# A change to a kernel

A Trainium2 kernel in raw Bass. Each change is traced through the code before it is run; then its result is given, and at the end why.

## The inputs

From the reference program:

~~~python
D_MODEL = 1024
BATCH = 1
SEQ = 1024
DEPTH = 1
DEC_BATCH = 8
DEC_SEQ = 1
PAST_LEN = 4096
PAGE_SIZE = 128
SWA_CONFIGS = ((128, 1), (512, 4), (2048, 16))
N_SWA_GROUPS = 3
SWA_HEADS = 8
SWA_HEAD_DIM = 64
SWA_WIDTH = N_SWA_GROUPS * SWA_HEADS * SWA_HEAD_DIM
SWA_OUT = SWA_HEADS * SWA_HEAD_DIM
SWA_BLOCK = 128
DN_HEADS = 8
DN_DK = 128
DN_DV = 128
DN_CONV = 4
DN_CONV_DIM = DN_HEADS * (2 * DN_DK + DN_DV)
DN_CHUNK = 64
N_EXPERT_GROUPS = 4
EXPERTS_PER_GROUP = 8
N_EXPERTS = N_EXPERT_GROUPS * EXPERTS_PER_GROUP
TOP_K_IN_GROUP = 2
D_EXPERT = 512
MOE_BLOCK = 128
EPS = 1e-6
IN_SIZES = (SWA_WIDTH, SWA_WIDTH, SWA_WIDTH, DN_CONV_DIM, DN_HEADS, DN_HEADS, DN_HEADS * DN_DV, D_MODEL, D_MODEL)
IN_WIDTH = 3 * SWA_WIDTH + DN_CONV_DIM + 2 * DN_HEADS + DN_HEADS * DN_DV + 2 * D_MODEL
kernel_name = "dilated_swa_gdn_hmoe_step"
~~~

The reference program's inputs, by name, type and shape:

~~~text
x_prompt: float32 [1, 1024, 1024]
x_sample: float32 [8, 1, 1024]
cache_swa0_kv: float32 [1, 8, 128, 2, 8, 64]
cache_swa1_kv: float32 [1, 8, 512, 2, 8, 64]
cache_swa2_kv: float32 [1, 8, 2048, 2, 8, 64]
state_dn_conv: float32 [1, 8, 3, 3072]
state_dn_S: float32 [1, 8, 8, 128, 128]
ln1_g: float32 [1, 1024]
w_in: float32 [1, 1024, 10768]
q_norm_g: float32 [1, 3, 64]
k_norm_g: float32 [1, 3, 64]
dn_conv_w: float32 [1, 4, 3072]
dn_a_log: float32 [1, 8]
dn_dt_bias: float32 [1, 8]
dn_norm_g: float32 [1, 128]
w_out_a: float32 [1, 512, 1024]
w_out_b: float32 [1, 1024, 1024]
w_o: float32 [1, 1024, 1024]
ln2_g: float32 [1, 1024]
w_rg: float32 [1, 1024, 4]
b_rg: float32 [1, 4]
w_re: float32 [1, 1024, 32]
b_re: float32 [1, 32]
w_e_gate: float32 [1, 32, 1024, 512]
w_e_up: float32 [1, 32, 1024, 512]
w_e_down: float32 [1, 32, 512, 1024]
~~~

## The kernel

This version passes the check below. Parts that the changes do not touch are left out, as marked.

~~~python
from contextlib import ExitStack
import concourse.bass as bass
from concourse import mybir
F32 = mybir.dt.float32
BF16 = mybir.dt.bfloat16
I32 = mybir.dt.int32
U32 = mybir.dt.uint32
ALU = mybir.AluOpType
ACT = mybir.ActivationFunctionType
AX = mybir.AxisListType
P = 128
D = 1024
KD = D // P
SEQ = 1024
NB = 8
TOK = SEQ + NB
NT = SEQ // P
EPS = 1e-6
NG, NH, E = 3, 8, 64
HW = NH * E
SWA = ((128, 1), (512, 4), (2048, 16))
# ... lines 22 to 28 left out
OROW = HW + 2 * NH
NEG = -1.0e30
NE, NGE, EPG = 32, 4, 8
# ... lines 32 to 43 left out
def bcast(ap, shape):
    return ap.to_broadcast(shape)
# ... lines 46 to 59 left out
def weight_plan():
    plan = []
    for g in range(NG):
        plan += [("q", g), ("k", g), ("v", g)]
    plan += [("dn", h) for h in range(DNH)]
    for kind in ("ga", "gb", "wb", "wo"):
        plan += [(kind, 0), (kind, 1)]
# ... lines 67 to 71 left out
def load_chunk(sp, m, n):
    kind, i = m.plan[n]
    slot = m.ring[:, SLOTS[n], :]
    before = [j for j in range(n) if SLOTS[j] == SLOTS[n]]
    if before and before[-1] in m.last_use:
        sp.wait_ge(*m.last_use[before[-1]])
    if kind in "qkv":
        c = {"q": COL_Q, "k": COL_K, "v": COL_V}[kind] + i * HW
        parts = [(slot.rearrange("p (k n) -> p k n", k=KD), m.w_in_v[:, :, c:c + HW])]
    elif kind == "dn":
# ... lines 82 to 84 left out
    elif kind in ("ga", "gb"):
        c = (COL_GA if kind == "ga" else COL_GB) + i * 512
        parts = [(slot.rearrange("p (k n) -> p k n", k=KD), m.w_in_v[:, :, c:c + 512])]
    elif kind == "wb":
# ... lines 89 to 93 left out
    for dst, src in parts:
        sp.dma_start(dst, src).then_inc(m.w_landed[SLOTS[n]], 16)
def chunk(pe, m, kind, i):
    n = m.plan.index((kind, i))
    pe.wait_ge(m.w_landed[SLOTS[n]], 16 * sum(dmas_of(m.plan, j) for j in range(n + 1) if SLOTS[j] == SLOTS[n]))
    return m.ring[:, SLOTS[n], :]
def stage_constants(nc, m):
    with nc.Block() as block:
        @block.sync
        def _(sp):
            for dst, src in m.small_loads:
                sp.dma_start(dst, src).then_inc(m.small_landed, 16)
            sp.wait_ge(m.small_landed, 16 * len(m.small_loads))
        @block.gpsimd
        def _(pool):
            step = Chain(pool, m.pool_step)
            nc.gpsimd.iota(m.odd, pattern=[[1, P]], base=0, channel_multiplier=1).then_inc(m.iota_ready, 1)
            for ap, value in ((m.ident, 0.0), (m.ones, 1.0), (m.minus_half, -0.5)):
                step(nc.gpsimd.memset(ap, value))
            step(nc.gpsimd.affine_select(out=m.ident, in_=m.ident, compare_op=ALU.not_equal, fill=1.0, base=0,
                                         pattern=[[-1, P]], channel_multiplier=1))
            step(nc.gpsimd.tensor_copy(m.ident_b, m.ident))
# ... lines 116 to 122 left out
def semaphore(nc, m, name):
    m.taken.append(nc.alloc_semaphore(name))
    return m.taken[-1]
def semaphores(nc, m, stage, names):
    return {x: semaphore(nc, m, f"{stage}_{x}") for x in names.split()}
def build_masks(nc, m, pool):
    step = Chain(pool, m.mask_step)
    step(nc.gpsimd.memset(m.scratch_mask, 0.0))
    yield
    step(nc.gpsimd.tensor_scalar(m.qk_gain[:, 0], m.qk_gain[:, 0], float(E) ** -0.5, None, ALU.mult))
    yield
    step(nc.gpsimd.affine_select(out=m.triu, in_=m.ones, compare_op=ALU.is_ge, fill=0.0, base=0,
                                 pattern=[[1, P]], channel_multiplier=-1))
    yield
    step(nc.gpsimd.memset(m.pick_row, 0.0))
    yield
    step(nc.gpsimd.affine_select(out=m.pick_row, in_=m.pick_row, compare_op=ALU.not_equal, fill=1.0, base=0,
                                 pattern=[[-1, NB], [0, P]], channel_multiplier=1))
    yield
    step(nc.gpsimd.memset(m.pick_col, 0.0))
    yield
    step(nc.gpsimd.affine_select(out=m.pick_col, in_=m.pick_col, compare_op=ALU.not_equal, fill=1.0, base=0,
                                 pattern=[[-1, NB], [1, NB]], channel_multiplier=0))
    yield
    step(nc.gpsimd.affine_select(out=m.scratch_mask[:, 0:P], in_=m.scratch_mask[:, 0:P],
                                 compare_op=ALU.is_ge, fill=NEG, base=0,
                                 pattern=[[1, P]], channel_multiplier=-1))
    yield
    step(nc.gpsimd.affine_select(out=m.scratch_mask[:, P:2 * P], in_=m.scratch_mask[:, P:2 * P],
                                 compare_op=ALU.is_ge, fill=NEG, base=0,
                                 pattern=[[-1, P]], channel_multiplier=1))
    yield
    step(nc.gpsimd.tensor_copy(m.mask_band, m.scratch_mask))
    yield
    step(nc.gpsimd.tensor_tensor(m.mask_pair, m.scratch_mask[:, P:2 * P], m.odd_f, ALU.add))
    yield
    step(nc.gpsimd.memset(m.scratch_mask, 0.0))
    yield
    step(nc.gpsimd.affine_select(out=m.scratch_mask[:, 0:P], in_=m.scratch_mask[:, 0:P],
                                 compare_op=ALU.is_ge, fill=NEG, base=0,
                                 pattern=[[1, P]], channel_multiplier=-1))
    yield
    step(nc.gpsimd.tensor_copy(m.mask_decay, m.scratch_mask[:, 0:P]))
def stage_norm1(nc, m):
    tiles = [(t, P) for t in range(NT)] + [(NT, NB)]
    XB = 4
    with ExitStack() as ctx:
        xs = ctx.enter_context(nc.sbuf_tensor("n1_x", [P, XB, D], F32))
        hs = ctx.enter_context(nc.sbuf_tensor("n1_h", [P, 2, D], F32))
        junk = ctx.enter_context(nc.sbuf_tensor("n1_junk", [P, D], F32))
        ssq = ctx.enter_context(nc.sbuf_tensor("n1_ssq", [P, 2, 3], F32))
        hps = ctx.enter_context(nc.psum_tensor("n1_hps", [P, 2, KD, P], F32))
        x_landed = [semaphore(nc, m, f"n1_x_landed{i}") for i in range(XB)]
        squares_summed, rstd_ready, normed, turned, written, rstd_step = (
            semaphore(nc, m, f"n1_{x}") for x in
            ("squares_summed", "rstd_ready", "normed", "turned", "written", "rstd_step"))
        with nc.Block() as block:
            @block.sync
            def _(sp):
                for t, n in tiles:
                    if t >= XB:
                        sp.wait_ge(normed, t - XB + 1)
                    src = m.x_prompt[t * P:(t + 1) * P, :] if t < NT else m.x_sample
                    sp.dma_start(xs[0:n, t % XB, :], src).then_inc(x_landed[t % XB], 16)
# ... lines 187 to 228 left out
            def _(pe):
                for t, n in tiles:
# ... lines 231 to 233 left out
                    for k in range(KD):
                        last = nc.tensor.transpose(hps[:, t % 2, k, 0:n], hs[0:n, t % 2, k::KD], m.ident[0:n, 0:n])
                    last.then_inc(turned, 1)
def stage_attention(nc, m):
    jobs = [(g, t) for g in range(NG) for t in range(NT + 1)]
    prompt = [j for j in jobs if j[1] < NT]
    number = {j: n for n, j in enumerate(prompt)}
    def rows(t):
        return P if t < NT else NB
    def has_prev(g, t):
        return (g == 0 and t > 0) or (g == 1 and t % 2 == 1)
    with ExitStack() as ctx:
        def sb(name, shape, dt=F32):
            return ctx.enter_context(nc.sbuf_tensor("at_" + name, shape, dt))[:]
        qn = sb("qn", [P, HW])
        sq = sb("sq", [P, 2, HW])
        stat = sb("stat", [P, 2, 3, NH])
        kv = sb("kv", [P, 3, 2, HW])
        kT = sb("kT", [P, 2, 4, P])
        late = m.oBT.rearrange("p h t -> p (h t)")[:, 3 * NG * HW + NB * P:]
        prob, pT = (late[:, 1024 * i:1024 * (i + 1)].rearrange("p (a h k) -> p a h k", a=2, h=2) for i in range(2))
        qT = late[:, 2048:2560].rearrange("p (h k) -> p h k", h=4)
        orow = sb("orow", [P, 2, OROW])
        pq, pk, po, tps = (ctx.enter_context(nc.psum_tensor(f"at_p{i}", [P, 512], F32))[:] for i in range(4))
        pv = pq
        sbanks = ctx.enter_context(nc.psum_tensor("at_scores", [P, 2, 2, 512], F32))[:]
        sps = sbanks[:, :, :, 0:2 * P]
        tk = sbanks[:, 1, 0, :]
        S = semaphores(nc, m, "at", "q_projected k_projected v_projected q_squared k_squared q_summed k_summed "
                       "q_rstd k_rstd q_scaled k_scaled q_normed k_normed v_copied q_turned k_turned qT_ready "
                       "kT_ready scores_ready max_ready probs_ready probs_turned pT_ready heads_done o_ready "
                       "q_mean k_mean")
        kv_out = [semaphore(nc, m, f"at_kv_out{i}") for i in range(3)]
        o_out = [semaphore(nc, m, f"at_o_out{i}") for i in range(2)]
        for g in range(NG):
# ... lines 269 to 284 left out
        with nc.Block() as block:
# ... lines 286 to 316 left out
            def _(pe):
                def projections(n):
# ... lines 319 to 321 left out
                    for w, (name, bank) in enumerate((("q", pq), ("k", pk), ("v", pv))):
# ... lines 323 to 327 left out
                        for k in range(KD):
# ... lines 329 to 333 left out
                            yield
                def fill(source, n):
# ... lines 336 to 354 left out
                def turn_probs(a, hp):
# ... lines 356 to 359 left out
                    for h in range(2):
                        for blk in range(not has_prev(g, t), 2):
                            c = h * 2 * P + blk * P
                            mm = nc.tensor.transpose(tps[:, c:c + P], prob[:, hp % 2, h, blk * P:(blk + 1) * P],
                                                     m.ident)
                    mm.then_inc(S["probs_turned"], 1)
# ... lines 366 to 379 left out
                def turn_qk(n):
                    a = number[jobs[n]]
                    for which, src, bank in (("q", qn, tps), ("k", kv[:, n % 3, 0, :], tk)):
# ... lines 383 to 387 left out
                        for hp in range(4):
                            mm = nc.tensor.transpose(bank[:, hp * P:(hp + 1) * P], src[:, hp * P:(hp + 1) * P], m.ident)
                        mm.then_inc(S[which + "_turned"], 1)
                for att, nxt in steps:
                    source = projections(jobs.index(nxt)) if nxt else iter(())
                    if att:
# ... lines 394 to 399 left out
                        fill(source, 6)
                        turn_probs(a, 0)
                        scores(a, 2)
                        fill(source, 6)
# ... lines 404 to 406 left out
                        fill(source, 6)
                        weigh_values(a, 1)
                        turn_probs(a, 2)
                        fill(source, 5)
                        weigh_values(a, 2)
                        turn_probs(a, 3)
                        fill(source, 1)
                        weigh_values(a, 3)
                    fill(source, 24)
# ... lines 416 to 418 left out
            def _(dve):
                def row_max(a, hp):
# ... lines 421 to 425 left out
                    nc.vector.tensor_reduce(orow[:, a % 2, HW + 2 * hp:HW + 2 * hp + 2], sps[:, hp % 2, :, first:2 * P],
                                            AX.X, ALU.max, negate=True).then_inc(S["max_ready"], 1)
                def copy_pT(a, hp):
                    g, t = prompt[a]
                    first = P * (not has_prev(g, t))
                    dve.wait_ge(S["probs_turned"], 4 * a + hp + 1)
# ... lines 432 to 482 left out
            def _(act):
# ... lines 484 to 490 left out
                def exps(a, hp):
# ... lines 492 to 494 left out
                    if 4 * a + hp >= 2:
                        act.wait_ge(S["probs_turned"], 4 * a + hp - 1)
                    for h in range(2):
                        c = 2 * hp + h
                        nc.scalar.activation(prob[:, hp % 2, h, first:2 * P],
                                             sps[:, hp % 2, h, first:2 * P], ACT.Exp,
                                             bias=orow[:, a % 2, HW + c:HW + c + 1],
                                             accum_out=orow[:, a % 2, HW + NH + c:HW + NH + c + 1]
                                             ).then_inc(S["probs_ready"], 1)
                for att, nxt in steps:
# ... lines 505 to 523 left out
                    if att:
                        act.wait_ge(S["heads_done"], 4 * a + 4)
                        nc.scalar.activation(orow[:, a % 2, 0:HW], po[:, :], ACT.Copy).then_inc(S["o_ready"], 1)
            @block.gpsimd
            def _(pool):
                for n, (g, t) in enumerate(jobs):
                    r = rows(t)
                    for w, which in enumerate("qk"):
# ... lines 532 to 543 left out
                        else:
                            if t < NT and number[(g, t)] >= 1:
                                pool.wait_ge(S["q_turned"], number[(g, t)])
                            dst = qn if t < NT else m.q_s[:, g, :]
# ... lines 548 to 552 left out
def stage_decode_attention(nc, m):
    with ExitStack() as ctx:
        def sb(name, shape, dt=F32):
            return ctx.enter_context(nc.sbuf_tensor("da_" + name, shape, dt))[:]
        keys, vals = ([m.ring[:, j, :].rearrange("p (b c) -> p b c", b=NB) for j in js] for js in ((0, 1), (2, 5)))
        o_s = sb("o_s", [NB, NG, OROW])
        prod = sb("prod", [P, 2, HW])
        weighed = sb("weighed", [P, 2, HW])
        score = sb("score", [P, NH, NB])
        pT = sb("pT", [P, NH, NB])
# ... lines 563 to 569 stand in the diff
        late = m.oBT.rearrange("p h t -> p (h t)")[0:28, 3 * NG * HW + NB * P:]
# ... lines 571 to 577 stand in the diff
        with nc.Block() as block:
            @block.sync
            def _(sp):
                for part, c in ((conv_rows[0], slice(0, 20 * P)), (conv_rows[1], slice(20 * P, 24 * P))):
                    sp.dma_start(part[0:24], m.conv_state_rows[:, c]).then_inc(rows_landed, 16)
                    sp.dma_start(part[24:28], m.conv_w_rows[:, c]).then_inc(rows_landed, 16)
# ... lines 584 to 614 stand in the diff
                        mm = nc.tensor.transpose(sT[:, h, :], score[:, h, :], m.ident)
                    mm.then_inc(S["scores_turned"], 1)
                    pe.wait_ge(S["exp_done"], g + 1)
                    for h in range(NH):
# ... lines 619 to 626 stand in the diff
                        mm.then_inc(S["summed_over_keys"], 1)
            @block.vector
            def _(dve):
                step = Chain(dve, S["dve_step"])
                heads = "p (h e) -> p h e"
                def scores(g):
# ... lines 633 to 640 stand in the diff
                    step(nc.vector.tensor_reduce(s_new[:, 0], new.rearrange(heads, h=NH), AX.X, ALU.add))
                def softmax(g):
                    row = o_s[:, g, :]
                    dve.wait_ge(S["scores_turned"], g + 1)
                    step(nc.vector.tensor_reduce(s_new[:, 3], sT, AX.X, ALU.max))
                    step(nc.vector.tensor_tensor(s_new[:, 3], s_new[:, 3], s_new[:, 0], ALU.max))
                    step(nc.vector.tensor_tensor(prob, sT, bcast(s_new[:, 3].unsqueeze(2), [NB, NH, P]), ALU.subtract))
                    nc.vector.tensor_tensor(s_new[:, 1], s_new[:, 0], s_new[:, 3], ALU.subtract).then_inc(S["shifted"], 1)
                    step(nc.vector.tensor_scalar(row[:, HW:HW + NH], s_new[:, 3], -1.0, None, ALU.mult))
                    dve.wait_ge(S["exp_done"], g + 1)
                    dve.wait_ge(S["new_exp_done"], g + 1)
                    dve.wait_ge(S["probs_turned"], g + 1)
                    nc.vector.tensor_copy(pT, pb).then_inc(S["pT_ready"], 1)
                    step(nc.vector.tensor_reduce(row[:, HW + NH:OROW], prob, AX.X, ALU.add))
                    step(nc.vector.tensor_tensor(row[:, HW + NH:OROW], row[:, HW + NH:OROW], s_new[:, 2], ALU.add))
                def finish(g):
# ... lines 657 to 660 left out
                    nc.vector.tensor_tensor(row[:, 0:HW], acc, new, ALU.add).then_inc(S["o_ready"], 1)
                    dve.wait_ge(S["o_ready"], g + 1)
                dve.wait_ge(conv_turned, 1)
                for a, n in ((0, 16), (1, 8)):
                    c = slice(16 * a, 16 * a + n)
                    nc.vector.tensor_copy(m.conv_state[:, c].rearrange("p c b i -> p c (b i)"), conv_ps[:, a, 0:n, 0:24])
                    nc.vector.tensor_copy(m.conv_w[:, c], conv_ps[:, a, 0:n, 24:28])
                scores(0)
                for g in range(NG):
                    softmax(g)
                    if g + 1 < NG:
# ... lines 672 to 674 left out
            def _(act):
                for g in range(NG):
                    act.wait_ge(S["shifted"], g + 1)
                    nc.scalar.activation(prob, prob, ACT.Exp).then_inc(S["exp_done"], 1)
                    nc.scalar.activation(s_new[:, 2], s_new[:, 1], ACT.Exp).then_inc(S["new_exp_done"], 1)
            @block.gpsimd
            def _(pool):
                for g in range(NG):
                    pool.wait_ge(vals_landed[g], 16)
                    pool.wait_ge(S["pT_ready"], g + 1)
                    for b in range(NB):
# ... lines 686 to 688 left out
                        nc.gpsimd.tensor_tensor(weighed[:, b % 2].rearrange("p (h e) -> p h e", h=NH),
                                                vals[g % 2][:, b].rearrange("p (h e) -> p h e", h=NH),
                                                bcast(pT[:, :, b].unsqueeze(2), [P, NH, E]), ALU.mult
                                                ).then_inc(S["values_weighed"], 1)
def stage_deltanet(nc, m):
    G3, C3 = 3, TOK // 3
    NC = NT
    with ExitStack() as ctx:
        def sb(name, shape, dt=F32):
            return ctx.enter_context(nc.sbuf_tensor("dn_" + name, shape, dt))[:]
# ... lines 699 to 713 left out
        S_ = sb("S", [P, 2, P])
# ... lines 715 to 721 left out
        bankp = [ctx.enter_context(nc.psum_tensor(f"dn_p{i}", [P, 512], F32))[:] for i in range(3)]
        x = [ctx.enter_context(nc.psum_tensor(f"dn_x{i}", [P, 4, P], F32))[:] for i in range(5)]
        qk_bank = [b.rearrange("p (c k) -> p c k", c=4) for b in bankp[0:2]]
        kv_bank = [x[4], bankp[2].rearrange("p (c k) -> p c k", c=4)] * 2
        S = semaphores(nc, m, "dn", "ba_done gates_stepped dve_step g_ready gc_done act_gates gates_ready projected "
# ... lines 727 to 732 left out
        S_stored = [semaphore(nc, m, f"dn_S_stored{i}") for i in range(2)]
# ... lines 734 to 736 left out
        WPOS = {"q": 0, "k": 1, "v": 2, "z": 3}
# ... lines 738 to 746 left out
        with nc.Block() as block:
# ... lines 748 to 766 left out
            def _(pe):
# ... lines 768 to 779 left out
                def projections(h):
# ... lines 781 to 783 left out
                    for kind, part in head_items():
                        which = "kq".find(part)
                        if kind == "ssq":
# ... lines 787 to 795 left out
                            yield
                            continue
                        for j in range(G3):
                            if read[j]:
                                pe.wait_ge(*read[j])
                            if kind == "proj":
                                for k in range(KD):
# ... lines 803 to 807 left out
                                    yield
                                acts += 1
                                read[j] = (S["evac_act"], acts)
                            else:
                                pe.wait_ge(S["rs_ready"], 2 * h + which + 1)
                                for t, n, col in chunks_of(j):
                                    mm = nc.tensor.matmul(bankp[j][:, col:col + n],
                                                          bcast(rs[0:n, which, 1, t:t + 1], [n, P]), m.ident[0:n, 0:n],
# ... lines 816 to 819 left out
                                yield
                def fill(source, n):
# ... lines 822 to 824 left out
                def prepare(h):
# ... lines 826 to 845 left out
                    for i, (src, u) in enumerate(((k, 0), (k, 1), (v, 0), (v, 1))):
# ... lines 847 to 852 left out
                        for c in range(4):
                            mm = nc.tensor.transpose(kv_bank[i][:, c, :], own(src, 4 * u + c), m.ident)
# ... lines 855 to 862 left out
                    for u in range(2):
                        pe.wait_ge(S["Tt_ready"], 2 * h + u + 1)
                        for c in range(4):
                            mm = nc.tensor.transpose(x[2 + u][:, c, :], Tt[:, 4 * u + c, :], m.ident)
# ... lines 867 to 897 left out
                def turn_o(h):
                    for u in range(2):
# ... lines 900 to 902 left out
                        for c in range(4):
                            mm = nc.tensor.transpose(x[u][:, c, :], o_all[:, 4 * u + c, :], m.ident)
# ... lines 905 to 930 left out
                for h in range(-1, DNH):
                    source = projections(h + 1) if h + 1 < DNH else iter(())
                    for c in range(NC):
                        for point in range(3):
                            if h >= 0:
                                recur(h, c, point)
                            fill(source, 4)
# ... lines 938 to 1044 left out
            def _(dve):
# ... lines 1046 to 1076 left out
                def conv_taps(h, part, tap):
                    i = W_ORDER.index(part)
                    cw = 8 * WPOS[part] + h
# ... lines 1080 to 1218 left out
            def _(pool):
                step = Chain(pool, S["pool_step"])
                def tap0(h, part):
                    i = W_ORDER.index(part)
                    cw = 8 * WPOS[part] + h
# ... lines 1224 to 1229 left out
                    nc.gpsimd.tensor_copy(m.tails[:, cw, :], raw[:, SEQ:SEQ + 11]).then_inc(S["tails_kept"], 1)
# ... lines 1231 to 1238 left out
                for lev, s in enumerate((1, 2, 4, 8, 16, 32, 64)):
                    view = level[:, lev, :].rearrange("p (b x r) -> p b x r", x=2, r=s)[:, :, 1, :]
                    step(nc.gpsimd.memset(view, 1.0))
                    step(nc.gpsimd.affine_select(out=view, in_=view, compare_op=ALU.is_ge, fill=0.0, base=0,
                                                 pattern=[[-2 * s, P // (2 * s)], [0, s]], channel_multiplier=1))
                    step(nc.gpsimd.affine_select(out=view, in_=view, compare_op=ALU.is_ge, fill=0.0, base=s - 1,
                                                 pattern=[[2 * s, P // (2 * s)], [0, s]], channel_multiplier=-1))
# ... lines 1246 to 1274 left out
def stage_decode_deltanet(nc, m):
    HB = DNH * NB
    with ExitStack() as ctx:
        def sb(name, shape, dt=F32):
            return ctx.enter_context(nc.sbuf_tensor("dd_" + name, shape, dt))[:]
        def ps(name, shape):
            return ctx.enter_context(nc.psum_tensor("dd_" + name, shape, F32))[:]
# ... lines 1282 to 1292 left out
        S = semaphores(nc, m, "dd", "diag_ready gates_spread eg_ready step qk_spread multiplied vnew_ready v_spread "
# ... lines 1294 to 1399 left out
def stage_mix(nc, m):
    with ExitStack() as ctx:
        def sb(name, shape, dt=F32):
            return ctx.enter_context(nc.sbuf_tensor("mx_" + name, shape, dt))[:]
# ... lines 1404 to 1411 left out
        prod = ctx.enter_context(nc.psum_tensor("mx_prod", [P, 6, 512], F32))[:]
        oA_ps = ctx.enter_context(nc.psum_tensor("mx_oA", [P, 4, P], F32))[:]
        mix_ps = ctx.enter_context(nc.psum_tensor("mx_mix", [P, 4, P], F32))[:]
        S = semaphores(nc, m, "mx", "w_a_landed ln_done lse_ready exp_done merge_step oA_ready oA_turned oAT_ready "
# ... lines 1416 to 1419 left out
        o_landed = semaphore(nc, m, "mx_o_landed")
# ... lines 1421 to 1425 left out
        with nc.Block() as block:
            @block.sync
            def _(sp):
# ... lines 1429 to 1433 left out
                for t, r in TILES[1:]:
                    sp.wait_ge(S["oA_ready"], t)
                    sp.wait_ge(S["oA_turned"], t)
                    src = m.o_scr[t * P:(t + 1) * P] if t < NT else m.o_s_scr
                    sp.dma_start(o_in[0:r], src).then_inc(o_landed, 16)
# ... lines 1439 to 1450 left out
            def _(pe):
# ... lines 1452 to 1460 left out
                for t, r in TILES:
                    for i, (kind, half) in enumerate(items):
# ... lines 1463 to 1487 left out
                        else:
                            w = chunk(pe, m, "wb" if kind == "yb" else kind, half).rearrange("p (k n) -> p k n", k=KD)
                            src = m.oBT if kind == "yb" else m.hT
# ... lines 1491 to 1497 left out
            def _(act):
                for t, r in TILES:
# ... lines 1500 to 1503 left out
                    nc.scalar.activation(lse[0:r], lse[0:r], ACT.Exp).then_inc(S["exp_done"], 1)
# ... lines 1505 to 1515 left out
            def _(dve):
                step = Chain(dve, S["merge_step"])
                def merge(t, r):
# ... lines 1519 to 1525 left out
                    dve.wait_ge(S["exp_done"], t + 1)
# ... lines 1527 to 1562 left out
def stage_residual(nc, m):
    with ExitStack() as ctx:
        def sb(name, shape, dt=F32):
            return ctx.enter_context(nc.sbuf_tensor("rs_" + name, shape, dt))[:]
# ... lines 1567 to 1573 left out
        S = semaphores(nc, m, "rs", "x1_done x1_ready squared mean_ready rstd_ready h_ready h_turned hT_ready "
                       "logits_done logits_ready zeroed")
        x_landed = [semaphore(nc, m, f"rs_x_landed{i}") for i in range(2)]
        h_stored = [semaphore(nc, m, f"rs_h_stored{i}") for i in range(2)]
        with nc.Block() as block:
            @block.sync
            def _(sp):
                def load(t, r):
                    if t >= 2:
                        sp.wait_ge(S["x1_ready"], 2 * (t - 1))
                    src = m.x_prompt[t * P:(t + 1) * P, :] if t < NT else m.x_sample
                    sp.dma_start(xs[0:r, t % 2, :], src).then_inc(x_landed[t % 2], 16)
# ... lines 1586 to 1680 left out
def load_expert(sp, m, w, e, p):
    src = (m.w_e_gate, m.w_e_up, m.w_e_down)[w][bass.ds(e, 1)].rearrange("a (p k) n -> (a p) (k n)", p=P)
    sp.dma_start(m.ring[:, 3 * p + w, :], src).then_inc(m.expert_landed[w][p], 16)
def stage_route(nc, m):
    T = NT + 1
    with ExitStack() as ctx:
        def sb(name, shape, dt=F32):
            return ctx.enter_context(nc.sbuf_tensor("rt_" + name, shape, dt))[:]
        count_i = sb("count_i", [P, P], I32)
        count_f, by128, by2, keys = (sb(x, [P, P]) for x in ("count_f", "by128", "by2", "keys"))
# ... lines 1691 to 1699 left out
        shifted = sb("shifted", [P, T, NGE])
# ... lines 1701 to 1709 left out
        before = sb("before", [P, T + 1, NE])
# ... lines 1711 to 1725 left out
        S = semaphores(nc, m, "rt", "iotas step exp_done shifted second_ready pool_step consts hots_ready ranked "
# ... lines 1727 to 1729 left out
        with nc.Block() as block:
# ... lines 1731 to 1737 left out
            def _(pool):
                step = Chain(pool, S["pool_step"])
                nc.gpsimd.iota(count_i, pattern=[[1, P]], base=0, channel_multiplier=0).then_inc(S["iotas"], 1)
                nc.gpsimd.iota(token_i, pattern=[[P, T]], base=0, channel_multiplier=1).then_inc(S["iotas"], 1)
                step(nc.gpsimd.memset(valid, 1.0))
                step(nc.gpsimd.affine_select(out=valid[:, NT:T], in_=valid[:, NT:T], compare_op=ALU.is_ge, fill=0.0,
                                             base=NB - 1, pattern=[[0, 1]], channel_multiplier=-1))
                step(nc.gpsimd.memset(upto_mask, 1.0))
                nc.gpsimd.affine_select(out=upto_mask, in_=upto_mask, compare_op=ALU.is_ge, fill=0.0, base=0,
                                        pattern=[[1, NE], [-1, NE]], channel_multiplier=0).then_inc(S["consts"], 1)
            @block.scalar
            def _(act):
                act.wait_ge(S["shifted"], 1)
                nc.scalar.activation(shifted, shifted, ACT.Exp).then_inc(S["exp_done"], 1)
                act.wait_ge(S["second_ready"], 1)
                nc.scalar.activation(e2, e2, ACT.Exp).then_inc(S["exp_done"], 1)
# ... lines 1754 to 1766 left out
            def _(dve):
                step = Chain(dve, S["step"])
                def first_hot(out, x, n, key):
                    step(nc.vector.tensor_reduce(top[:, key], x, AX.X, ALU.max))
                    step(nc.vector.tensor_tensor(out, x, bcast(top[:, key].unsqueeze(2), [P, T, n]), ALU.is_equal))
                    step(nc.vector.tensor_tensor(out, out, bcast(keys[:, 0:n].unsqueeze(1), [P, T, n]), ALU.mult))
# ... lines 1773 to 1779 left out
                step(nc.vector.tensor_scalar(keys, count_f, -1.0, 64.0, ALU.mult, ALU.add))
                first_hot(group, lg, NGE, 0)
                nc.vector.tensor_tensor(shifted, lg, bcast(top[:, 0].unsqueeze(2), [P, T, NGE]), ALU.subtract
                                        ).then_inc(S["shifted"], 1)
# ... lines 1784 to 1797 left out
                dve.wait_ge(S["exp_done"], 2)
                step(nc.vector.tensor_reduce(pg, shifted, AX.X, ALU.add))
# ... lines 1800 to 1845 left out
def stage_experts(nc, m):
    pairs_max = (MAXB - 2) // 2
    with ExitStack() as ctx:
        def sb(name, shape, dt=F32):
            return ctx.enter_context(nc.sbuf_tensor("ex_" + name, shape, dt))[:]
# ... lines 1851 to 1859 left out
        x_ps = ctx.enter_context(nc.psum_tensor("ex_x_turned", [P, KD, P], F32))[:]
        g_ps, u_ps = (ctx.enter_context(nc.psum_tensor("ex_ps_" + n, [P, 512], F32))[:] for n in "gu")
        h_ps = ctx.enter_context(nc.psum_tensor("ex_h_turned", [P, 4, P], F32))[:]
        y_ps = ctx.enter_context(nc.psum_tensor("ex_y_ps", [P, 2, 512], F32))[:]
        S = semaphores(nc, m, "ex", "gate_done up_done down_done x_turned xT_ready silu_done hid_ready hid_turned "
                       "hidT_ready y_copied column_ready fetch_next all_stored")
        g_landed, u_landed, d_landed = m.expert_landed
        x_landed, y_stored = ([semaphore(nc, m, f"ex_{n}{p}") for p in range(2)] for n in ("x_landed", "y_stored"))
        def pairs(kind):
            return nc.values_load(m.n_pairs[0:1, 0:1], engines=(kind,), min_val=1, max_val=pairs_max)
        with nc.Block() as block:
# ... lines 1871 to 1914 left out
            def _(pe):
                n = pairs(CE.PE)
                def turn_x(p, half):
                    for c in range(4):
                        k = 4 * half + c
                        mm = nc.tensor.transpose(x_ps[:, k, :], x[:, p, k::KD], m.ident)
# ... lines 1921 to 1924 left out
                with pe.Fori(0, n) as i:
                    for p in range(2):
# ... lines 1927 to 1940 left out
                        for k in range(4):
                            mm = nc.tensor.transpose(h_ps[:, k, :], hid[:, k::4], m.ident)
# ... lines 1943 to 1995 left out
def stage_combine(nc, m):
    with ExitStack() as ctx:
        y = ctx.enter_context(nc.sbuf_tensor("cb_y", [P, 2, 2, D], F32))[:]
        out = ctx.enter_context(nc.sbuf_tensor("cb_out", [P, 2, D], F32))[:]
        first_added, both_added = (semaphore(nc, m, "cb_" + n) for n in ("first_added", "both_added"))
        y_landed, stored = ([semaphore(nc, m, f"cb_{n}{p}") for p in range(2)] for n in ("y_landed", "stored"))
# ... lines 2002 to 2043 left out
def build(nc, a, out):
    m = Shared()
    m.plan = weight_plan()
    m.last_use = {}
    m.taken = []
    m.n_outputs = 0
    m.x_prompt = a["x_prompt"].rearrange("a t d -> (a t) d")
    m.x_sample = a["x_sample"].rearrange("b t d -> (b t) d")
    m.w_in_v = a["w_in"].rearrange("a (p k) n -> (a p) k n", k=KD)
    m.w_out_a = a["w_out_a"].rearrange("a k n -> (a k) n")
    m.w_out_b = a["w_out_b"].rearrange("a k n -> (a k) n")
# ... lines 2055 to 2060 stand in the diff
    m.s_conv = out["s_conv"].rearrange("a b i c -> (a b) i c")
    m.p_conv = out["p_conv"].rearrange("a b i c -> (a b i) c")
    m.p_S = out["p_S"].rearrange("a b h k v -> (a b h) k v")
    m.s_S = out["s_S"].rearrange("a b h k v -> (a b) h k v")
    m.state_S = a["state_dn_S"].rearrange("a b h k v -> (a b) h k v")
    m.caches = [a[f"cache_swa{g}_kv"].rearrange("a b t k h e -> t (a b) (k h e)") for g in range(NG)]
    m.o_scr = nc.dram_tensor("o_scratch", [SEQ, NG, OROW], F32, kind="Internal").ap()
    m.y_scr = nc.dram_tensor("y_scratch", [(MAXB - 2) * P, D], F32, kind="Internal").ap()
    m.y_prompt = out["y_prompt"].rearrange("a t d -> (a t) d")
    m.y_sample = out["y_sample"].rearrange("b t d -> (b t) d")
    m.w_e_gate, m.w_e_up, m.w_e_down = (a[n].rearrange("a e k n -> (a e) k n") for n in
                                        ("w_e_gate", "w_e_up", "w_e_down"))
    m.h2_scr = nc.dram_tensor("h_scratch", [TOK, D], F32, kind="Internal").ap()
    ctx = ExitStack()
    with ctx:
        def sb(name, shape, dt=F32):
            return ctx.enter_context(nc.sbuf_tensor(name, shape, dt))[:]
        m.hT = sb("hT", [P, KD, TOK])
        m.ring = sb("ring", [P, RING, SLOT])
        m.ident, m.ones, m.triu = (sb(x, [P, P]) for x in ("ident", "ones", "triu"))
        m.oBT = sb("oBT", [P, DNH, TOK])
        early = m.oBT.rearrange("p h t -> p (h t)")[0:NB]
        m.q_s = early[:, 0:NG * HW].rearrange("p (g c) -> p g c", g=NG)
        m.kv_s = early[:, NG * HW:3 * NG * HW].rearrange("p (g w c) -> p g w c", g=NG, w=2)
        m.pick_row = early[:, 3 * NG * HW:3 * NG * HW + NB * P].rearrange("p (b c) -> p b c", b=NB)
        m.w_ba = sb("w_ba", [P, KD, 16])
        m.dt_bias, m.neg_a = (sb(x, [P, DNH]) for x in ("dt_bias", "neg_a"))
        m.beta_all, m.g_all = (sb(x, [P, NT + 1, DNH]) for x in ("beta_all", "g_all"))
        m.conv_w = sb("conv_w", [P, 24, 4])
        m.conv_state = sb("conv_state", [P, 24, NB, 3])
        m.tails = sb("tails", [P, 24, 11])
        m.dn_s = sb("dn_s", [P, 4, DNH, NB])
        m.dn_gain = sb("dn_gain", [P, 1])
        m.ident_b = sb("ident_b", [P, P], BF16)
        m.scratch_mask = m.oBT[:, 6, 0:2 * P]
        m.odd = m.oBT[:, 7, 0:P].bitcast(I32)
        m.odd_f = m.oBT[:, 7, P:2 * P]
        m.mask_band = sb("mask_band", [P, 2 * P], BF16)
        m.mask_pair, m.mask_decay = (sb(x, [P, P], BF16) for x in ("mask_pair", "mask_decay"))
# ... lines 2100 to 2112 left out
        x1 = m.oBT.rearrange("p h t -> p (h t)")
        m.x1 = [x1[:, t * D:(t + 1) * D] for t in range(NT)] + [m.hT[0:NB, 0, 0:D]]
        m.qk_gain = sb("qk_gain", [P, 2, NG, E])
# ... lines 2116 to 2123 left out
        m.small_loads = [
            (m.w_router[:, :, 0:4], a["w_rg"].rearrange("a (p k) n -> (a p) k n", k=KD)),
            (m.w_router[:, :, 4:36], a["w_re"].rearrange("a (p k) n -> (a p) k n", k=KD)),
            (m.b_router[:, 0:4], a["b_rg"].to_broadcast([P, 4])),
            (m.b_router[:, 4:36], a["b_re"].to_broadcast([P, 32])),
            (m.w_ba, m.w_in_v[:, :, COL_BETA:COL_BETA + 16]),
            (m.dt_bias, a["dn_dt_bias"].to_broadcast([P, DNH])),
            (m.neg_a, a["dn_a_log"].to_broadcast([P, DNH])),
# ... lines 2132 to 2134 left out
            (m.qk_gain[:, 0], a["q_norm_g"].rearrange("a g e -> a (g e)").to_broadcast([P, NG * E]).rearrange("p (g e) -> p g e", g=NG)),
            (m.qk_gain[:, 1], a["k_norm_g"].rearrange("a g e -> a (g e)").to_broadcast([P, NG * E]).rearrange("p (g e) -> p g e", g=NG)),
# ... lines 2137 to 2151 left out
def kernel(**inputs):
# ... lines 2153 to 2157 left out
    a = {n: nc.dram_tensor("in_" + n, shape, F32, kind="ExternalInput").ap() for n, shape in _SHAPES.items()}
    out = {n: nc.dram_tensor("out_" + n, shape, F32, kind="ExternalOutput").ap() for n, shape in _OUTS}
# ... lines 2160 to 2162 left out
~~~

## The check

Each version is built for the chip and then run in the instruction-level simulator with its race detector on. The run must end, and the outputs must be finite and agree with the reference within bounds. A version can fail by a data race, a semaphore race, a deadlock, NaN or inf, wrong values, a read of memory that it has not written, or a refusal by the build. The simulator fills memory that was never written with NaN and refuses most reads of bytes that still belong to an earlier tile.

## Change 1, to the kernel above

~~~diff
--- before.py
+++ after.py
@@ -563,7 +563,9 @@
         prob = sb("prob", [NB, NH, P])
         new = sb("new", [NB, HW])
         s_new = sb("s_new", [NB, 4, NH])
-        qb = ctx.enter_context(nc.psum_tensor("da_qb", [P, 2, 512], F32))[:]
+        QB = 3
+        qb = sb("qb", [P, QB, HW])
+        q_spread = [semaphore(nc, m, f"da_q_spread{i}") for i in range(QB)]
         sT = ctx.enter_context(nc.psum_tensor("da_sT", [P, NH, P], F32))[0:NB]
         pb = ctx.enter_context(nc.psum_tensor("da_pb", [P, 512], F32))[:, 0:NH * NB].rearrange("p (h b) -> p h b", h=NH)
         acc = ctx.enter_context(nc.psum_tensor("da_acc", [P, 512], F32))[0:NB]
@@ -571,7 +573,7 @@
         conv_rows = [late[:, 0:20 * P], sb("conv_rows", [28, 4 * P])]
         conv_ps = ctx.enter_context(nc.psum_tensor("da_conv", [P, 2, 16, 32], F32))[:]
         rows_landed, conv_turned = (semaphore(nc, m, "da_" + n) for n in ("rows_landed", "conv_turned"))
-        S = semaphores(nc, m, "da", "q_spread scored dve_step scores_turned shifted exp_done new_exp_done probs_turned "
+        S = semaphores(nc, m, "da", "q_stored scored dve_step scores_turned shifted exp_done new_exp_done probs_turned "
                        "pT_ready values_weighed summed_over_keys o_ready o_stored")
         keys_landed = [semaphore(nc, m, f"da_keys_landed{g}") for g in range(NG)]
         vals_landed = [semaphore(nc, m, f"da_vals_landed{g}") for g in range(NG)]
@@ -584,31 +586,33 @@
                 sp.dma_start(m.s_conv[:, 0:2, :], m.conv_state_rows.rearrange("(b i) c -> b i c", i=3)[:, 1:3, :]
                              ).then_inc(m.outputs_stored, 16)
                 m.n_outputs += 1
-                for g in range(NG):
-                    d = SWA[g][1]
+                sp.dma_start(m.q_scr, m.q_s.rearrange("p g c -> p (g c)")).then_inc(S["q_stored"], 16)
+                sp.wait_ge(S["q_stored"], 16)
+                def load_keys(g):
                     if g >= 2:
                         sp.wait_ge(S["scored"], NB * (g - 1))
-                    sp.dma_start(keys[g % 2], m.caches[g][0:P * d:d, :, 0:HW]).then_inc(keys_landed[g], 16)
+                    sp.dma_start(keys[g % 2], m.caches[g][0:P * SWA[g][1]:SWA[g][1], :, 0:HW]
+                                 ).then_inc(keys_landed[g], 16)
+                def load_vals(g):
                     if g >= 2:
                         sp.wait_ge(S["values_weighed"], NB * (g - 1))
-                    sp.dma_start(vals[g % 2], m.caches[g][0:P * d:d, :, HW:2 * HW]).then_inc(vals_landed[g], 16)
+                    sp.dma_start(vals[g % 2], m.caches[g][0:P * SWA[g][1]:SWA[g][1], :, HW:2 * HW]
+                                 ).then_inc(vals_landed[g], 16)
+                extra = {0: lambda: load_keys(0), 4: lambda: load_vals(0), 8: lambda: load_keys(1),
+                         10: lambda: load_vals(1), 13: lambda: load_keys(2), 20: lambda: load_vals(2)}
+                for n in range(NG * NB):
+                    if n in extra:
+                        extra[n]()
+                    if n >= QB:
+                        sp.wait_ge(S["scored"], n - QB + 1)
+                    g, b = divmod(n, NB)
+                    sp.dma_start(qb[:, n % QB, :], m.q_scr[b:b + 1, g * HW:(g + 1) * HW].to_broadcast([P, HW])
+                                 ).then_inc(q_spread[n % QB], 16)
                 sp.wait_ge(S["o_ready"], NG)
                 sp.dma_start(m.o_s_scr, o_s).then_inc(S["o_stored"], 16)
                 sp.wait_ge(S["o_stored"], 16)
             @block.tensor
             def _(pe):
-                def spread_q(n):
-                    if n >= 2:
-                        pe.wait_ge(S["scored"], n - 1)
-                    nc.tensor.matmul(qb[:, n % 2, :], m.pick_row[:, n % NB, :], m.q_s[:, n // NB, :],
-                                     start=True, stop=True).then_inc(S["q_spread"], 1)
-                pe.wait_ge(rows_landed, 64)
-                for cw in range(24):
-                    src = conv_rows[0][:, cw * P:(cw + 1) * P] if cw < 20 else conv_rows[1][:, (cw - 20) * P:(cw - 19) * P]
-                    mm = nc.tensor.transpose(conv_ps[:, cw // 16, cw % 16, 0:28], src, m.ident[0:28, 0:28])
-                mm.then_inc(conv_turned, 1)
-                for b in range(NB):
-                    spread_q(b)
                 for g in range(NG):
                     pe.wait_ge(S["scored"], NB * (g + 1))
                     for h in range(NH):
@@ -619,8 +623,6 @@
                         mm = nc.tensor.transpose(pb[:, h, :], prob[:, h, :], m.ident[0:NB, 0:NB])
                     mm.then_inc(S["probs_turned"], 1)
                     for b in range(NB):
-                        if g + 1 < NG:
-                            spread_q((g + 1) * NB + b)
                         pe.wait_ge(S["values_weighed"], g * NB + b + 1)
                         mm = nc.tensor.matmul(acc, m.pick_col[:, b, :], weighed[:, b % 2, :],
                                               start=(b == 0), stop=(b == NB - 1))
@@ -633,8 +635,8 @@
                     dve.wait_ge(keys_landed[g], 16)
                     for b in range(NB):
                         n = g * NB + b
-                        dve.wait_ge(S["q_spread"], n + 1)
-                        step(nc.vector.tensor_tensor(prod[:, b % 2], keys[g % 2][:, b, :], qb[:, n % 2, :], ALU.mult))
+                        dve.wait_ge(q_spread[n % QB], 16 * (n // QB + 1))
+                        step(nc.vector.tensor_tensor(prod[:, b % 2], keys[g % 2][:, b, :], qb[:, n % QB, :], ALU.mult))
                         nc.vector.tensor_reduce(score[:, :, b], prod[:, b % 2].rearrange(heads, h=NH), AX.X, ALU.add
                                                 ).then_inc(S["scored"], 1)
                     step(nc.vector.tensor_tensor(new, m.q_s[:, g], m.kv_s[:, g, 0], ALU.mult))
@@ -2055,6 +2057,7 @@
     m.w_o = a["w_o"].rearrange("a k n -> (a k) n")
     m.p_swa = [out[f"p_swa{g}"].rearrange("a b t k h e -> (a b t) (k h e)") for g in range(NG)]
     m.s_swa = [out[f"s_swa{g}"].rearrange("a b t k h e -> (a b t) k (h e)") for g in range(NG)]
+    m.q_scr = nc.dram_tensor("q_s_scratch", [NB, NG * HW], F32, kind="Internal").ap()
     m.o_s_scr = nc.dram_tensor("o_s_scratch", [NB, NG, OROW], F32, kind="Internal").ap()
     m.conv_w_rows = a["dn_conv_w"].rearrange("a i c -> (a i) c")
     m.conv_state_rows = a["state_dn_conv"].rearrange("a b i c -> (a b i) c")
~~~

### Trace

1. The diff, hunk by hunk.
 - Tensors: `qb` changes from a PSUM tensor of two 2 KiB banks to SBUF `sb("qb", [P, QB, HW])` with `QB = 3`; the list `q_spread[0..2]` is new.
 - Semaphore names: `q_spread` leaves dictionary `S` and `q_stored` enters.
 - SP queue: a store of `m.q_s` to `m.q_scr`, a wait, `load_keys`/`load_vals` called at set points, and 24 broadcast loads into `qb[:, n % 3, :]`.
 - PE queue: `spread_q`, the `rows_landed` wait, 24 transposes into `conv_ps`, `mm.then_inc(conv_turned, 1)`, and the opening loop of `spread_q(b)` go; so does the call inside the values loop.
 - DVE queue: the wait in `scores` becomes `q_spread[n % QB]`, with slot `n % QB`.
 - `build`: a new DRAM tensor `q_s_scratch`, `[8, 1536]`.

2. Tensors and space. `qb` takes 3 * 512 * 4 = 6144 bytes per partition. The stage's visible SBUF is then `o_s` 6336, `prod` 4096, `weighed` 4096, `score` and `pT` 256 each, `prob` 4096, `new` 2048, `s_new` 128, `qb` 6144, `conv_rows` 2048, which is 29504. For comparison, `stage_norm1` holds 16384 + 8192 + 4096 + 24 = 28696, so the stage grows to about 0.8 KiB above that one. The global total needs left-out sizes (`RING`, `SLOT`, lines 2100 to 2123) and cannot be formed; the printed lines show no overflow. PSUM use falls.

3. Store of q. `sp.dma_start(m.q_scr, m.q_s.rearrange("p g c -> p (g c)"))` has `[8, 1536]` on both sides. `m.q_s` is written in `stage_attention` through `dst = qn if t < NT else m.q_s[:, g, :]`, in an earlier block. Does a broadcast read of `m.q_scr` run before its write lands? `sp.wait_ge(S["q_stored"], 16)` stands between them on the same issuer. The Trainium skill's DMA page says that the full 16 means all data has landed, so that read is ordered.

4. Broadcast loads. For n = 0, 1, 2 the slots 0, 1, 2 are filled with no wait. For n = 3, `sp.wait_ge(S["scored"], 1)` needs score 0 to be done, which was the reader of slot 0. For n = 12, slot 0 again, the wait is `scored >= 10`, which covers n = 9. For n = 23, slot 2, the wait is 21, covering n = 20. Each reader waits for 16 * (n // 3 + 1) on its slot's own semaphore: n = 0 for 16, n = 12 for 80, n = 23 (slot 2) for 128. Slot 2 receives n = 2, 5, ..., 23, eight loads, hence 128. Could two loads in flight share one semaphore? Load n + 3 is issued only after `scored >= n + 1`, and that score followed the wait on load n, so no. Source `m.q_scr[b:b + 1, g * HW:(g + 1) * HW].to_broadcast([P, HW])` reads row b, which a DMA source may repeat.

5. Points of the key and value loads. Keys 0 come at n = 0, before `q_spread` 0, and values 0 at n = 4. Keys 1 come at 8 and values 1 at 10. Keys 2 come at 13 with a wait for `scored >= 8`; the queue has by then passed `scored >= 10` at n = 12, so it is met. Values 2 at 20 wait for `values_weighed >= 8`. That needs softmax(0) to reach its `pT` copy, while DVE may go on to `scores(1)`; the order on lines 672 to 674 is left out. Softmax(0) precedes them in the printed loop, and Pool's weighing of group 0 needs `vals_landed[0]`, issued at n = 4, and `pT_ready >= 1`. PE sums group 0 independently of SP. No cycle arises from these points alone.

6. Group boundary. Group 0 scores use n = 0..7, whose loads wait at most for `scored >= 5`. SP then runs ahead into n = 8, 9, 10 while DVE is in softmax(0), and blocks at n = 11 on `scored >= 9`. Values 1 are issued at n = 10 before that wait, so group 1 can be weighed. This pacing closes.

7. Operand legality. `tensor_tensor(prod[:, b % 2], keys..., qb[:, n % QB, :])` now has two SBUF inputs, both starting at partition 0, so the quadrant rule of the Trainium skill's VectorE page is satisfied.

8. Removed PE block, and the waits that go with it. The block contained `pe.wait_ge(rows_landed, 64)`, the 24 transposes into `conv_ps[:, cw // 16, cw % 16, 0:28]`, and `mm.then_inc(conv_turned, 1)`. Is any of this re-added? The plus lines on PE are none: after the change `_(pe)` opens straight with `for g in range(NG):` and `pe.wait_ge(S["scored"], NB * (g + 1))`. No plus line on another engine increments `conv_turned` or writes `conv_ps`.
 Who still waits? The unchanged DVE lines read `dve.wait_ge(conv_turned, 1)` ahead of `nc.vector.tensor_copy(m.conv_state[:, c]..., conv_ps[:, a, 0:n, 0:24])`, and `scores(0)` comes after them. `conv_turned` is a local name of this stage, made by `rows_landed, conv_turned = (...)`. The left-out lines of the stage are the body of `finish`, the tail of the DVE loop behind that same wait, and a few lines in Pool's value loop; none lies where the PE transposes stood.

9. Following the stop. DVE sits at `conv_turned >= 1` with the value 0. `scored` stays 0. PE waits at its first line for `scored >= 8`. SP issues the stores, `load_keys(0)` and loads n = 0, 1, 2, then blocks at n = 3 on `scored >= 1`. ACT waits for `shifted >= 1` and Pool for `pT_ready >= 1`; both come from DVE after the stuck wait. No engine can move. Could a fault show before this? The accesses made by then are the SP DMAs of steps 3 and 4 and the `rows_landed` loads into `conv_rows`. The first is ordered by `q_stored`, the others go to separate bytes, and nothing reads `conv_ps` since the wait precedes the copy.

10. Weighing. Slot reuse, semaphore counts and the DRAM round trip close. The missing increment of `conv_turned` is certain on every schedule and is met before any reader of the new buffer runs. The forecast is a hang in the decode attention stage.

Verdict before the run: it deadlocks (chance of passing: 3 in 100).

### Result

The version deadlocked.

~~~text
DeadlockException: Deadlock detected!
simulate(): machine quiescent with 50 timeline(s) still parked — deadlock:
  core 0 I-5095: parked on SemWait { wait: SyncWait { sync_type: semaphore, id: 126, ant_name: Some("da_scored"), wait_mode: sem_ge_imm, wait_value: Some(1), wait_reg: None }, receive_overhead_ns: 0 }
  core 0 I-5149: parked on SemWait { wait: SyncWait { sync_type: semaphore, id: 126, ant_name: Some("da_scored"), wait_mode: sem_ge_imm, wait_value: Some(8), wait_reg: None }, receive_overhead_ns: 29 }
~~~

## Trying a fix

Steps 8 and 9 found this: `conv_turned` has no increment. `I-5095`, `da_scored` at least 1, is SP at n = 3; `I-5149`, at least 8, is PE at g = 0. The repair restores the transposes and increment before PE's first `scored` wait.

~~~diff
--- before.py
+++ after.py
@@ -614,4 +614,9 @@
             @block.tensor
             def _(pe):
+                pe.wait_ge(rows_landed, 64)
+                for cw in range(24):
+                    src = conv_rows[0][:, cw * P:(cw + 1) * P] if cw < 20 else conv_rows[1][:, (cw - 20) * P:(cw - 19) * P]
+                    mm = nc.tensor.transpose(conv_ps[:, cw // 16, cw % 16, 0:28], src, m.ident[0:28, 0:28])
+                mm.then_inc(conv_turned, 1)
                 for g in range(NG):
                     pe.wait_ge(S["scored"], NB * (g + 1))
~~~

Four loads supply `rows_landed` with 64, PE fills `conv_ps` and raises `conv_turned`, and DVE reaches `scores(0)` without depending on `scored`. No allocation is added. The `q_spread` loads then run to n = 23 for the first time; their slot counts close, and `load_vals(2)` waits for group 0 only. The left-out tail of the DVE loop, likely `scores(g + 1)` and `finish(g)`, is the remaining small risk. Chance of passing: 92 in 100.

The patched version passed the check.

The run confirms that the missing PE block was the fault. The simulator then met no race or wrong value in the new loads; the patched version was not run on a chip. The patch cures the fault and keeps the broadcast loads, giving up nothing that the change set out to do. The forecast's order of `scores(g + 1)` and `finish(g)` is a guess at left-out lines, marked "likely".

## Why change 1 failed

The rule comes from the code: a wait whose increment no instruction performs never ends. Before the change the deleted PE block met DVE's wait and also filled `conv_ps`, which DVE copies next.

A chip would be harmed too (not run): its engines synchronize only through semaphores, and the Trainium skill's page on debugging hangs lists unsatisfiable waits as a cause.

The trace in hindsight. The forecast was right. Step 8 decided it, by searching for a replacement of the `conv_turned` increment, and step 9 followed it to the waits of SP and PE.

Step 9 has two false statements. "Pool for `pT_ready >= 1`" is wrong: Pool first meets `pool.wait_ge(vals_landed[g], 16)`, and `load_vals(0)` comes at n = 4, which SP never reaches. "The accesses made by then are the SP DMAs of steps 3 and 4" and the row loads omits `load_keys(0)` and the store to `m.s_conv`. Step 5's "PE sums group 0 independently of SP" is false as well: PE waits there for `scored` and `values_weighed`, which rest on SP's q loads, `load_keys(0)` and `load_vals(0)`. SP issues all of these before its wait at n = 20, so no cycle follows from it. The stop is unaffected.

Steps 5 and 8 touched left-out lines, but the verdict did not rest on them. The version reached simulation, so the space left open in step 2 sufficed; the patched version met no slot or pacing fault in the simulator.

To carry over. When a change removes a block from one engine because its main job moved elsewhere, list every increment in that block, find each wait on those semaphores that remains on any engine, and check that the increments left still reach its count. Here the q spreading moved to DMA, while the unrelated convolution transposes went out with it.
